# A change to a kernel

A Trainium2 kernel in Tile. Each change is traced through the code before it is run; then its result is given, and at the end why.

## The inputs

From the reference program:

~~~python
D_MODEL = 2048
BATCH = 1
SEQ = 512
DEPTH = 1
DEC_BATCH = 8
DEC_SEQ = 1
PAST_LEN = 2048
PAGE_SIZE = 128
N_HEADS = 8
N_KV_HEADS = 2
HEAD_DIM = 128
Q_PER_KV = N_HEADS // N_KV_HEADS
ATTN_WIDTH = N_HEADS * HEAD_DIM
KV_WIDTH = N_KV_HEADS * HEAD_DIM
IDX_HEADS = 16
IDX_DIM = 128
TOPK_MAX = 256
Q_BLOCK = 128
GMLP_WIDTH = 1024
GMLP_GROUPS = 8
GMLP_GROUP_DIM = GMLP_WIDTH // GMLP_GROUPS
CHUNK = 128
RMS_EPS = 1e-6
LN_EPS = 1e-5
SPLIT_SIZES = (ATTN_WIDTH, KV_WIDTH, KV_WIDTH, IDX_HEADS * IDX_DIM, IDX_HEADS, IDX_DIM, ATTN_WIDTH,
               GMLP_WIDTH, GMLP_WIDTH, GMLP_WIDTH, D_MODEL, D_MODEL)
IN_WIDTH = sum(SPLIT_SIZES)
kernel_name = "dsa_gmlp_gated_hybrid_step"
_first_inputs = setup_inputs
_narrow_inputs = setup_inputs
~~~

The reference program's inputs, by name, type and shape:

~~~text
x_prompt: float32 [1, 512, 2048]
x_sample: float32 [8, 1, 2048]
cache_k: float32 [1, 160, 128, 2, 128]
cache_v: float32 [1, 160, 128, 2, 128]
cache_k_idx: float32 [1, 160, 128, 128]
page_table: int32 [8, 16]
norm_in_g: float32 [1, 2048]
w_in: float32 [1, 2048, 11920]
w_proj_a: float32 [1, 1024, 2048]
w_proj_b: float32 [1, 1024, 2048]
w_out: float32 [1, 2048, 2048]
ln_g: float32 [1, 1024]
ln_b: float32 [1, 1024]
w_spatial: float32 [1, 8, 128, 128]
b_spatial: float32 [1, 8, 128]
norm_f_g: float32 [2048]
~~~

## The kernel

This version passes the check below. Parts that the changes do not touch are left out, as marked.

~~~python
from concourse import mybir
import concourse.bass as bass
import concourse.tile as tile
from concourse.masks import make_identity
from concourse._compat import with_exitstack
F32 = mybir.dt.float32
F32R = mybir.dt.float32r
I32 = mybir.dt.int32
U32 = mybir.dt.uint32
AF = mybir.ActivationFunctionType
ALU = mybir.AluOpType
AX = mybir.AxisListType
P = 128
D = 2048
NS = 8
S = 512
T = NS + S
HALF = T // 2
KT = D // P
NB = S // P
HD = 128
NIH = 16
GW = 1024
PAST = 2048
NPAGE = 16
TOPS = 256
TOPP = 128
C_Q, C_K, C_V, C_QI, C_WI, C_KI = 0, 1024, 1280, 1536, 3584, 3600
C_ZA, C_U, C_VB, C_ZB, C_GA, C_GB = 3728, 4752, 5776, 6800, 7824, 9872
SCALE = HD ** -0.5
WSCALE = (NIH ** -0.5) * (HD ** -0.5)
NEG = -1.0e30
GONE = -3.0e38
SLOTS = 37
LOOK = 2
GA_AHEAD = 4
NQI = T - P
DVE_SHARE = 0.9
DVE_MOST = 6000.0
def pos(c):
    return (c - 1) % NB
def off(c):
    return NS + P * pos(c)
@with_exitstack
def kernel_body(
    ctx, tc, x_prompt, x_sample, cache_k, cache_v, cache_k_idx, page_table, norm_in_g, w_in,
    w_proj_a, w_proj_b, w_out, ln_g, ln_b, w_spatial, b_spatial, norm_f_g,
    y_prompt, y_sample, new_k_p, new_v_p, new_ki_p, new_k_s, new_v_s, new_ki_s, new_gv_s,
):
    nc = tc.nc
    V = {"dve": 0.0, "credit": 0.0}
    class Counted:
        def __getattr__(self, name):
            f = getattr(nc.vector, name)
            def g(out, *a, **k):
# ... lines 56 to 58 left out
                if name in ("match_replace", "max_index"):
                    n = a[0].shape[-1] if name == "match_replace" else a[1].shape[-1]
                    n = max(n, out.shape[-1])
                elif name in ("max", "bn_stats", "tensor_reduce"):
                    src = k.get("in_", a[0] if a else None)
                    n = 1
                    for d in src.shape[1:]:
                        n *= d
                V["dve"] += 66 + n * (0.6 if name in ("tensor_scalar", "tensor_copy") else 1.042)
                return f(out, *a, **k)
            return g
    vec = Counted()
    const = ctx.enter_context(tc.tile_pool(name="const", bufs=1))
    hpool = ctx.enter_context(tc.tile_pool(name="hpool", bufs=1))
    wraw = ctx.enter_context(tc.tile_pool(name="wraw", bufs=3))
    wspl = ctx.enter_context(tc.tile_pool(name="wspl", bufs=LOOK + 1))
    pools = {}
    dram = ctx.enter_context(tc.tile_pool(name="scratch", bufs=1, space=bass.MemoryType.DRAM))
    psm = ctx.enter_context(tc.tile_pool(name="psm", bufs=2, space=bass.MemoryType.PSUM))
    pss = ctx.enter_context(tc.tile_pool(name="pss", bufs=4, space=bass.MemoryType.PSUM))
    ctx.enter_context(tc.manual_schedule())
    xp = x_prompt[0]
    xs = x_sample.rearrange("b o d -> (b o) d")
    yp = y_prompt[0]
    ys = y_sample.rearrange("b o d -> (b o) d")
    w_in2 = w_in[0]
    def TT(name, shape=(P, T), dt=F32):
        return pools["t"].tile(list(shape), dt, tag="t", name=name)
    def SB(name, shape=(P, 512)):
        return pss.tile(list(shape), F32, tag="s", name=name)
    def f32(ap):
        return ap.bitcast(F32)
    def mm3(out, ah, al, bh, bl, start, stop):
        nc.tensor.matmul(out, lhsT=ah, rhs=bh, start=start, stop=False)
        nc.tensor.matmul(out, lhsT=ah, rhs=bl, start=False, stop=False)
        nc.tensor.matmul(out, lhsT=al, rhs=bh, start=False, stop=stop)
    def sub(out, a, b):
        vec.tensor_tensor(out, a, b, op=ALU.subtract)
    def add(out, a, b):
        vec.tensor_tensor(out, a, b, op=ALU.add)
    def mul(out, a, b):
        vec.tensor_tensor(out, a, b, op=ALU.mult)
    def hilo(hi, lo, src):
        nc.scalar.activation(hi, src, AF.Copy)
        sub(lo, src, f32(hi))
    def halves(t):
        return t.rearrange("p (a n) -> p a n", a=2)
    ident = const.tile([P, P], F32, name="ident")
    make_identity(nc, ident)
    cbias = const.tile([P, P], F32, name="cbias")
    nc.gpsimd.memset(cbias, 0.0)
    nc.gpsimd.affine_select(out=cbias, in_=cbias, compare_op=ALU.is_ge, fill=NEG, base=0,
                            pattern=[[-1, P]], channel_multiplier=1)
    gT = const.tile([P, KT], F32, name="gT")
    newt = const.tile([P, 16], F32, name="newt")
    def rsqrt(r, v):
        n, w = v.shape
        nc.scalar.activation(r, v, AF.Sqrt)
        vec.reciprocal(r, r)
        t = newt[:n, :w]
        if w == 1:
            vec.scalar_tensor_tensor(t, r, v, r, op0=ALU.mult, op1=ALU.mult)
        else:
            mul(t, r, r)
            mul(t, t, v)
        vec.tensor_scalar(t, t, -0.5, 1.5, op0=ALU.mult, op1=ALU.add)
        mul(r, r, t)
    groups = []
    def group(ap, col, nk, rhs, evacs, cuts=((0, HALF), (HALF, T))):
        groups.append((ap, col, nk, rhs, evacs, cuts))
    hT_hi = hpool.tile([P, KT, T], F32R, name="hT_hi")
    hT_lo = hpool.tile([P, KT, T], F32R, name="hT_lo")
    def rhs_h(k):
        return hT_hi[:, k, :], hT_lo[:, k, :]
    raws = []
    chunks = []
    raw_tiles = {}
    spl_tiles = {}
    state = {"raw": 0, "ps": None}
    def build():
        for ap, col, nk, rhs, evacs, cuts in groups:
            r0 = len(raws)
            for kc in range(nk // 8):
                raws.append((ap, col, kc))
            for u in range(2):
                for kc in range(nk // 8):
                    chunks.append(dict(raw=r0 + kc, u=u, kc=kc, first=kc == 0, last=kc == nk // 8 - 1,
                                       free=u == 1, rhs=rhs, evac=evacs[u], cuts=cuts))
    def load_raw(halved=False):
        r = state["raw"]
        if r >= len(raws):
            return
        ap, col, kc = raws[r]
        t = wraw.tile([P, 8, 256], F32, name="raw")
        src = ap[kc * 1024:(kc + 1) * 1024, col:col + 256].rearrange("(k p) c -> p k c", p=P)
        for c0, c1 in ((0, P), (P, 2 * P)) if halved else ((0, 2 * P),):
            nc.sync.dma_start(t[:, :, c0:c1], src[:, :, c0:c1])
        raw_tiles[r] = t
        state["raw"] = r + 1
    def split(i):
        if i >= len(chunks):
            return
        ch = chunks[i]
        src = raw_tiles[ch["raw"]][:, :, ch["u"] * P:(ch["u"] + 1) * P]
        hi = wspl.tile([P, 8, P], F32R, name="whi")
        lo = wspl.tile([P, 8, P], F32R, name="wlo")
        for k in range(0, 8, 2 if i == 0 else 8):
            e = k + (2 if i == 0 else 8)
            hilo(hi[:, k:e], lo[:, k:e], src[:, k:e])
        spl_tiles[i] = (hi, lo)
        if ch["free"]:
            del raw_tiles[ch["raw"]]
            load_raw()
    def main_chunk(i, hook=None):
        ch = chunks[i]
        if ch["first"]:
            state["ps"] = psm.tile([P, 2, 512], F32, name="pm")
        ps = state["ps"]
        hi, lo = spl_tiles.pop(i)
        for k in range(8):
            kt = ch["kc"] * 8 + k
            if hook is not None:
                hook(kt)
            rh, rl = ch["rhs"](kt)
            for j, (w, a) in enumerate(((hi, rh), (hi, rl), (lo, rh))):
                for h, (t0, t1) in enumerate(ch["cuts"]):
                    nc.tensor.matmul(ps[:, h, :t1 - t0], lhsT=w[:, k, :], rhs=a[:, t0:t1],
                                     start=(ch["first"] and k == 0 and j == 0),
                                     stop=(ch["last"] and k == 7 and j == 2))
        return ps
    jobs, back = [], []
    def start(gen):
        jobs.append(gen)
    qsi = const.tile([P, NS, NIH], F32, name="qsi")
    qs = const.tile([P, NS, 8], F32, name="qs")
    zs = const.tile([P, 8, NS], F32, name="zs")
    wrow = const.tile([P, NB, NIH], F32, name="wrow")
    wrow_s = const.tile([NS, NIH], F32, name="wrow_s")
    kiTs = const.tile([P, NS], F32, name="kiTs")
    row = const.tile([NS, PAST + 1], F32, name="row")
    idxu = const.tile([NS, TOPS], U32, name="idxu")
    ridx = const.tile([P, 2, NS], I32, name="ridx")
    newm = const.tile([P, 2, NS], I32, name="newm")
    pt8 = const.tile([NS, NPAGE], I32, name="pt8")
    kidx_ix = const.tile([P, NS, 4], I32, name="kidx_ix")
    wsd = dram.tile([1, NS * NIH], F32, name="wsd")
    srd = dram.tile([NS, PAST], F32, name="srd")
    kd = dram.tile([NS, 256], F32, name="kd")
    vd = dram.tile([NS, 256], F32, name="vd")
    mixd = dram.tile([KT, P, T], F32, name="mixd")
    evacs_of = {}
    ob, oa = {}, {}
    def lz(name, *a):
        return lambda ps: evacs_of[name](*a)(ps)
    for j in range(0, 16, 2):
        group(w_in2, C_QI + j * P, KT, rhs_h, [lz("evac_qi", j), lz("evac_qi", j + 1)], ((0, NQI),))
    for kind, col in (("k", C_K), ("v", C_V)):
        group(w_in2, col, KT, rhs_h, [lz("evac_kv", kind, 0), lz("evac_kv", kind, 1)])
    for j in range(0, 8, 2):
        group(w_in2, C_VB + j * P, KT, rhs_h, [lz("evac_vb", j), lz("evac_vb", j + 1)])
    for j4 in (0, 4):
        for j in (j4, j4 + 2):
            group(w_in2, C_U + j * P, KT, rhs_h, [lz("evac_u", j), lz("evac_u", j + 1)])
        for j in (j4, j4 + 2):
            group(w_in2, C_ZB + j * P, KT, rhs_h, [lz("evac_zb", j), lz("evac_zb", j + 1)])
    for j in range(0, 16, 2):
        group(w_in2, C_GB + j * P, KT, rhs_h, [lz("evac_g", ("b", j)), lz("evac_g", ("b", j + 1))])
        group(w_proj_b[0], j * P, 8, lambda k: ob[k], [lz("evac_yb", j), lz("evac_yb", j + 1)])
    for j in range(0, 8, 2):
        group(w_in2, C_Q + j * P, KT, rhs_h, [lz("evac_q", j), lz("evac_q", j + 1)])
    for j in range(0, 8, 2):
        group(w_in2, C_ZA + j * P, KT, rhs_h, [lz("evac_za", j), lz("evac_za", j + 1)])
    ga = [(w_in2, C_GA + j * P, KT, rhs_h, [lz("evac_ga", j), lz("evac_ga", j + 1)]) for j in range(0, 16, 2)]
    ya = [(w_proj_a[0], j * P, 8, lambda k: oa[k], [lz("evac_ya", j), lz("evac_ya", j + 1)]) for j in range(0, 16, 2)]
    n = GA_AHEAD // 2
    order = ga[:n]
    for j in range(8):
        order.append(ya[j]) if j + n >= 8 else order.extend([ya[j], ga[j + n]])
    for g in order:
        group(*g)
    for j in range(0, 16, 2):
        group(w_out[0], j * P, KT, rhs_h, [lz("evac_out", j), lz("evac_out", j + 1)])
    build()
    sqw = const.tile([1, 1], F32, name="sqw")
    nc.scalar.activation(sqw, ident[:1, :1], AF.Sqrt)
    p0_cm = tc.tile_pool(name="rows", bufs=1)
    p0 = p0_cm.__enter__()
    xw = {}
    xst = p0.tile([NS, D], F32, name="xst")
    nc.sync.dma_start(xst, xs)
    for c in (1, 2, 3):
        xw[c] = p0.tile([P, D], F32, name=f"xw{c}")
        nc.sync.dma_start(xw[c], xp[c * P:(c + 1) * P])
        if c == 1:
            g16 = const.tile([KT, P], F32, name="g16")
            nc.sync.dma_start(g16, norm_in_g[0].rearrange("(k p) -> k p", p=P))
    load_raw(halved=True)
    load_raw()
    ptT = const.tile([NPAGE, NS], I32, name="ptT")
    nc.sync.dma_start(ptT, page_table.rearrange("b g -> g b"))
    nc.sync.dma_start(pt8, page_table)
    g16T = SB("g16T")
    nc.tensor.transpose(g16T[:, :KT], g16, ident[:KT, :KT])
    def kidx_rows_of():
        rhs9 = const.tile([NPAGE, NS + 1], F32, name="rhs9")
# ... lines 264 to 266 left out
        E16 = const.tile([NPAGE, P], F32, name="E16")
# ... lines 268 to 272 left out
        pcol = const.tile([P, 1], F32, name="pcol")
        nc.gpsimd.iota(pcol, pattern=[[0, 1]], base=0, channel_multiplier=1,
                       allow_small_or_imprecise_dtypes=True)
        q4 = const.tile([P, 4], F32, name="q4")
# ... lines 277 to 279 left out
        ps = SB("pgp")
        nc.tensor.matmul(ps[:, :NS + 1], lhsT=E16, rhs=rhs9, start=True, stop=True)
        yield
        seg4 = const.tile([P, 1], F32, name="seg4")
        vec.tensor_scalar(seg4, ps[:, NS:NS + 1], -32.0, None, op0=ALU.mult)
        vec.scalar_tensor_tensor(seg4, pcol, 4.0, seg4, op0=ALU.mult, op1=ALU.add)
        pg32 = const.tile([P, NS], F32, name="pg32")
        vec.tensor_scalar(pg32, ps[:, :NS], 32.0, seg4[:, 0:1], op0=ALU.mult, op1=ALU.add)
        vec.tensor_tensor(kidx_ix, pg32.unsqueeze(2).to_broadcast([P, NS, 4]),
                          q4.unsqueeze(1).to_broadcast([P, NS, 4]), op=ALU.add)
    ss = const.tile([P, 5, 2], F32, name="ss")
    rstd = const.tile([P, 5], F32, name="rstd")
    var = const.tile([P, 5], F32, name="var")
    junk = p0.tile([P, D], F32, name="junk")
    def square_sum(x, n, out):
        nc.scalar.activation(junk[:n], x, AF.Square, accum_out=out)
    def finish_stats(c, n, s):
        vec.tensor_scalar(var[:n, c:c + 1], s, 1.0 / D, 1e-6, op0=ALU.mult, op1=ALU.add)
        rsqrt(rstd[:n, c:c + 1], var[:n, c:c + 1])
    def row_tile(c, q):
        return xw[c][:, q * 512:(q + 1) * 512]
    def h_cols(ps, c0, c1, k):
        nc.scalar.activation(hT_hi[:, k, c0:c1], ps, AF.Copy, scale=gT[:, k:k + 1])
        vec.scalar_tensor_tensor(hT_lo[:, k, c0:c1], ps, gT[:, k:k + 1], f32(hT_hi[:, k, c0:c1]),
                                 op0=ALU.mult, op1=ALU.subtract)
    square_sum(xst, NS, ss[:NS, 4, 0:1])
    finish_stats(4, NS, ss[:NS, 4, 0:1])
    vec.tensor_scalar(xst, xst, rstd[:NS, 4:5], None, op0=ALU.mult)
    psx = SB("xsT", (P, KT, NS))
    for k in range(KT):
        nc.tensor.transpose(psx[:, k, :], xst[:, k * P:(k + 1) * P], ident[:NS, :NS])
    for c in (1, 2, 3):
        square_sum(xw[c], P, ss[:, c, 0:1])
        finish_stats(c, P, ss[:, c, 0:1])
        if c == 1:
            nc.scalar.activation(gT, g16T[:, :KT], AF.Copy)
        for q in range(4):
            vec.tensor_scalar(row_tile(c, q), row_tile(c, q), rstd[:, c:c + 1], None, op0=ALU.mult)
        if c == 1:
            xsg = const.tile([P, KT, NS], F32, name="xsg")
            mul(xsg, psx, gT.unsqueeze(2).to_broadcast([P, KT, NS]))
            hilo(hT_hi[:, :, 0:NS], hT_lo[:, :, 0:NS], xsg)
    def h_tile(k):
        if k >= KT:
            return
        ps = SB("xT")
        for c in (1, 2, 3):
            nc.tensor.transpose(ps[:, pos(c) * P:(pos(c) + 1) * P], xw[c][:, k * P:(k + 1) * P], ident)
        h_cols(ps[:, :3 * P], off(1), off(0), k)
    def first_block():
        x0 = [TT("x0", (P, 512)) for _ in range(4)]
        for q in range(4):
            nc.sync.dma_start(x0[q], xp[0:P, q * 512:(q + 1) * 512])
        yield
        jk = TT("jk", (P, 512))
        s4 = const.tile([P, 4], F32, name="s4")
        for q in range(4):
            nc.scalar.activation(jk, x0[q], AF.Square, accum_out=s4[:, q:q + 1])
        vec.tensor_reduce(ss[:, 0, 0:1], in_=s4, axis=AX.X, op=ALU.add)
        finish_stats(0, P, ss[:, 0, 0:1])
        for q in range(4):
            vec.tensor_scalar(x0[q], x0[q], rstd[:, 0:1], None, op0=ALU.mult)
        yield
        for k0 in range(0, KT, 4):
            ps = SB("x0T")
            for k in range(4):
                nc.tensor.transpose(ps[:, k * P:(k + 1) * P], x0[k0 // 4][:, k * P:(k + 1) * P], ident)
            yield
            for k in range(4):
                h_cols(ps[:, k * P:(k + 1) * P], off(0), T, k0 + k)
        start(wiki())
    wk_raw = []
    def load_wiki():
        for j in range(6):
            n = min(3, KT - 3 * j)
            t = TT("wkr", (P, n, 144))
            nc.sync.dma_start(t, w_in2[j * 384:j * 384 + n * P, C_WI:C_WI + 144].rearrange(
                "(k p) c -> p k c", p=P))
            wk_raw.append(t)
    def wiki():
# ... lines 360 to 365 left out
        yield
        def window(off):
            ps = SB("wkp")
            for k in range(KT):
                hi, lo = wk[k // 3]
                mm3(ps[:, :144], hT_hi[:, k, off:off + P], hT_lo[:, k, off:off + P],
                    hi[:, k % 3, :], lo[:, k % 3, :], k == 0, k == KT - 1)
            return ps
        kirow = TT("kirow", (P, NB, HD))
        kisr = TT("kisr", (NS, HD))
        def evac(c, ps):
            nc.scalar.activation(wrow[:, c, :], ps[:, :NIH], AF.Copy, scale=WSCALE)
            vec.tensor_copy(kirow[:, c, :], ps[:, NIH:144])
        p1, p2 = window(off(1)), window(off(2))
# ... lines 380 to 388 left out
        pt = SB("kiT")
# ... lines 390 to 403 left out
    qix = {}
    def evac_qi(h):
        def f(ps):
            hi, lo = TT("qih", (P, NQI), F32R), TT("qil", (P, NQI), F32R)
            hilo(hi, lo, ps[:, 0, :NQI])
            nc.scalar.activation(qsi[:, :, h], ps[:, 0, :NS], AF.Copy)
            qix[h] = (hi, lo)
        return f
# ... lines 412 to 441 left out
    def prompt_top():
        for b in (1, 2, 3):
            add(acc[b][:, P * b:], acc[b][:, P * b:], cbias)
        top = const.tile([P, NB, 8], F32, name="top")
        for _ in range(TOPP // 8):
            for b in (3, 2, 1):
                vec.max(top[:, b, :], acc[b])
                vec.match_replace(acc[b], top[:, b, :], acc[b], GONE)
                yield
        for b in (1, 2, 3):
            vec.tensor_scalar(acc[b], acc[b], GONE, NEG, op0=ALU.not_equal, op1=ALU.mult)
# ... lines 453 to 455 left out
    def gather_kidx(i):
        if i >= len(pieces):
            return
        b, q = pieces[i]
        t = TT("kg", (P, 512))
        nc.gpsimd.indirect_dma_start(
            out=t, out_offset=None, in_=kidx_rows,
            in_offset=bass.IndirectOffsetOnAxis(ap=kidx_ix[:, b, q:q + 1], axis=0))
        kg[i] = t
# ... lines 465 to 526 left out
    def sample_top():
        tops = const.tile([NS, 8], F32, name="tops")
        for r in range(TOPS // 8):
            ix = idxu[:, r * 8:(r + 1) * 8]
            for op in range(3):
                if op == 0:
                    vec.max(tops, row)
                elif op == 1:
                    vec.max_index(ix, tops, row)
                else:
                    vec.match_replace(row, tops, row, GONE)
                yield
        dl = const.tile([NS, NPAGE], F32, name="dl")
        io = const.tile([NS, NPAGE], F32, name="io")
        nc.gpsimd.iota(io, pattern=[[1, NPAGE]], base=0, channel_multiplier=0,
                       allow_small_or_imprecise_dtypes=True)
        dd = const.tile([NS, NPAGE], F32, name="dd")
        vec.tensor_copy(dl, pt8)
        sub(dl, dl, io)
        vec.tensor_scalar(dl, dl, 128.0, None, op0=ALU.mult)
        vec.tensor_copy(dd, dl)
        sub(dd[:, 1:], dl[:, 1:], dl[:, :NPAGE - 1])
        idf = TT("idf", (NS, TOPS))
        new = TT("new", (NS, TOPS))
        rf = TT("rf", (NS, TOPS))
        hot = TT("hot", (NS, TOPS))
        vec.tensor_copy(idf, idxu)
        vec.tensor_scalar(new, idf, float(PAST) - 0.5, None, op0=ALU.is_gt)
        vec.tensor_scalar(idf, idf, float(PAST - 1), None, op0=ALU.min)
        yield
        for j in range(NPAGE):
            vec.tensor_scalar(hot, idf, 128.0 * j - 0.5, dd[:, j:j + 1], op0=ALU.is_gt, op1=ALU.mult)
            add(rf, idf if j == 0 else rf, hot)
            if j % 4 == 3:
                yield
        start(sample_rows(rf, new))
    def sample_rows(rf, new):
        pt = SB("ridp", (P, 4, NS))
        for hh in range(2):
            nc.tensor.transpose(pt[:, hh, :], rf[:, hh * P:(hh + 1) * P], ident[:NS, :NS])
            nc.tensor.transpose(pt[:, 2 + hh, :], new[:, hh * P:(hh + 1) * P], ident[:NS, :NS])
        yield
        vec.tensor_copy(ridx, pt[:, 0:2, :])
        vec.tensor_copy(newm, pt[:, 2:4, :])
        V["ridx"] = True
    kf, vrows = {}, {}
    kvs = {"k": const.tile([NS, 2, HD], F32, name="krow_s"), "v": const.tile([NS, 2, HD], F32, name="vrow_s")}
    def evac_kv(kind, j):
        def f(ps):
            t = TT("kvf", (P, T))
            nc.scalar.activation(halves(t), ps[:, :, :HALF], AF.Copy)
            if kind == "k":
                kf[j] = t
            start(kv_rows(kind, j, t))
        return f
    def kv_rows(kind, j, t):
        pt = SB("kvp")
        for c in range(NB):
            nc.tensor.transpose(pt[:, c * P:(c + 1) * P], t[:, off(c):off(c) + P], ident)
        yield
        r = TT("kvr", (P, NB, HD))
        vec.tensor_copy(r, pt.rearrange("p (c d) -> p c d", c=NB))
        out = (new_k_p if kind == "k" else new_v_p)[0, 0, :, j, :]
# ... lines 590 to 592 left out
        p2 = SB("kvs")
# ... lines 594 to 599 left out
    G = {}
    def gmlp_setup():
# ... lines 602 to 628 left out
        ones = const.tile([1, P], F32, name="ones1")
# ... lines 630 to 634 left out
        G["w00"] = const.tile([P, 8], F32, name="w00")
        vec.tensor_copy(G["w00"], p0[:, :8])
    vr, vsr = {}, [None, None]
    stats = const.tile([P, NB, 8, 6], F32, name="stats")
    stats_s = const.tile([NS, 8, 6], F32, name="stats_s")
    mv = const.tile([P, 5, 2], F32, name="mv")
    lrs = const.tile([P, 5], F32, name="lrs")
    vnTs = const.tile([P, 8, NS], F32, name="vnTs")
    pre, tz = {}, {}
    def evac_vb(g):
        def f(ps):
            t = TT("vbf", (P, T))
            nc.scalar.activation(halves(t), ps[:, :, :HALF], AF.Gelu)
            start(vb_rows(g, t))
        return f
    def vb_rows(g, t):
        pt = SB("vbp")
        for c in range(NB):
            nc.tensor.transpose(pt[:, c * P:(c + 1) * P], t[:, off(c):off(c) + P], ident)
        p2 = SB("vbs")
        nc.tensor.transpose(p2[:NS, :P], t[:, :NS], ident)
        yield
        if g % 4 == 0:
            vsr[g // 4] = TT("vsr", (NS, 512))
        vr[g] = TT("vr", (P, NB, P))
        nc.scalar.activation(vr[g], pt.rearrange("p (c d) -> p c d", c=NB), AF.Copy)
        sl = vsr[g // 4][:, (g % 4) * P:(g % 4 + 1) * P]
        vec.tensor_copy(sl, p2[:NS, :P])
        for c in range(NB):
            vec.bn_stats(stats[:, c, g, :], vr[g][:, c, :])
        vec.bn_stats(stats_s[:, g, :], sl)
        if g == 7:
            yield
            for c in range(NB):
                vec.bn_aggr(mv[:, c, :], stats[:, c, :, :])
            nc.gpsimd.memset(mv[:, 4, :], 1.0)
            vec.bn_aggr(mv[:NS, 4, :], stats_s)
            vec.tensor_scalar(var, mv[:, :, 1], 1e-5, None, op0=ALU.add)
            rsqrt(lrs, var)
            yield
            for a in range(2):
                vec.tensor_scalar(vsr[a], vsr[a], mv[:NS, 4, 0:1], lrs[:NS, 4:5],
                                        op0=ALU.subtract, op1=ALU.mult)
                mul(vsr[a], vsr[a], G["lng"][a][:NS])
                add(vsr[a], vsr[a], G["lnb"][a][:NS])
                nc.gpsimd.dma_start(new_gv_s[0, :, 0, a * 512:(a + 1) * 512], vsr[a])
            p3 = SB("vnTp", (P, 8, NS))
            for k in range(8):
                nc.tensor.transpose(p3[:, k, :], vsr[k // 4][:, (k % 4) * P:(k % 4 + 1) * P], ident[:NS, :NS])
            yield
            vec.tensor_copy(vnTs, p3)
            for k in range(8):
                for c in range(NB):
                    vec.tensor_scalar(vr[k][:, c, :], vr[k][:, c, :], mv[:, c, 0:1], lrs[:, c:c + 1],
                                            op0=ALU.subtract, op1=ALU.mult)
                gsl = slice((k % 4) * P, (k % 4 + 1) * P)
                mul(vr[k], vr[k], G["lng"][k // 4][:, gsl].unsqueeze(1).to_broadcast([P, NB, P]))
                add(vr[k], vr[k], G["lnb"][k // 4][:, gsl].unsqueeze(1).to_broadcast([P, NB, P]))
                G["vn"] = k + 1
                if k % 2 == 1:
                    yield
    def evac_u(g):
        def f(ps):
            t = TT("uf", (P, T))
            nc.scalar.activation(halves(t), ps[:, :, :HALF], AF.Gelu)
            pre[g] = t
            start(mixing(g))
        return f
    def mixing(g):
        while G.get("vn", 0) <= g or "w00" not in G:
            yield
        wT = G["wT"][g // 4][:, g % 4, :]
        pt = SB("mxp")
        for c in range(NB):
            nc.tensor.matmul(pt[:, pos(c) * P:(pos(c) + 1) * P], lhsT=vr[g][:, c, :], rhs=wT, start=True, stop=True)
        yield
        bs = G["bs"][g // 4][:, (g % 4) * P:(g % 4 + 1) * P]
        m = TT("mx", (P, T))
        vec.tensor_tensor(m[:, NS:].rearrange("p (c t) -> p c t", c=NB),
                                pt.rearrange("p (c t) -> p c t", c=NB),
                                bs.unsqueeze(1).to_broadcast([P, NB, P]), op=ALU.add)
        vec.tensor_scalar(m[:, :NS], vnTs[:, g, :], G["w00"][:, g:g + 1], bs[:, 0:1],
                                op0=ALU.mult, op1=ALU.add)
        mul(pre[g], pre[g], m)
        G[("pre", g)] = True
    def evac_zb(g):
        def f(ps):
            t = TT("zf", (P, T))
            nc.scalar.activation(halves(t), ps[:, :, :HALF], AF.Silu)
            tz[g] = t
            start(gate_b(g))
        return f
    def gate_b(g):
        while ("pre", g) not in G:
            yield
        t = tz.pop(g)
        mul(t, t, pre.pop(g))
        ob[g] = (TT("obh", (P, T), F32R), TT("obl", (P, T), F32R))
        hilo(ob[g][0], ob[g][1], t)
    sig = {}
    def evac_g(key):
        def f(ps):
            t = TT("sg", (P, T))
            nc.scalar.activation(halves(t), ps[:, :, :HALF], AF.Sigmoid)
            sig[key] = t
        return f
    def evac_yb(d):
        def f(ps):
            t = TT("yb", (P, T))
            vec.tensor_tensor(halves(t), ps[:, :, :HALF], halves(sig.pop(("b", d))), op=ALU.mult)
            nc.gpsimd.dma_start(mixd[d], t)
        return f
    oT = {}
    kv_cur = {}
    def kv_split(kv):
        kh, kl = TT("kTh", (P, S), F32R), TT("kTl", (P, S), F32R)
        hilo(kh[:, :P], kl[:, :P], kf[kv][:, off(0):])
        hilo(kh[:, P:], kl[:, P:], kf[kv][:, off(1):off(0)])
        vh, vl = TT("vh", (P, NB, HD), F32R), TT("vl", (P, NB, HD), F32R)
        hilo(vh, vl, vrows[kv])
        kv_cur[kv] = (kh, kl, vh, vl)
    def evac_q(h):
        def f(ps):
            if h % 4 == 0:
                kv_split(h // 4)
            hi, lo = TT("qh", (P, T), F32R), TT("ql", (P, T), F32R)
            nc.scalar.activation(halves(hi), ps[:, :, :HALF], AF.Copy, scale=SCALE)
            vec.scalar_tensor_tensor(halves(lo), ps[:, :, :HALF], SCALE, f32(halves(hi)),
                                           op0=ALU.mult, op1=ALU.subtract)
            vec.tensor_scalar(qs[:, :, h], ps[:, 0, :NS], SCALE, None, op0=ALU.mult)
            start(attend(h, hi, lo))
            if h == 7:
                start(sample_attend())
        return f
    def attend(h, qh, ql):
        kh, kl, vh, vl = kv_cur[h // 4]
        sA, sB, sC = SB("sA"), SB("sB"), SB("sC")
        at = {3: sA[:, :512], 2: sB[:, :384], 1: sC[:, :256], 0: sB[:, 384:512]}
# ... lines 773 to 779 left out
        mx = const.tile([P, 4], F32, name="mx4", bufs=2)
        sm = const.tile([P, 4], F32, name="sm4", bufs=2)
# ... lines 782 to 812 left out
    def evac_za(h):
        def f(ps):
            t = TT("za", (P, T))
            nc.scalar.activation(halves(t), ps[:, :, :HALF], AF.Silu)
            start(gate_a(h, t))
        return f
    def gate_a(h, t):
        while h not in oT:
            yield
        vec.tensor_copy(zs[:, h, :], t[:, :NS])
        mul(t[:, NS:], t[:, NS:], oT.pop(h))
        oa[h] = (TT("oah", (P, T), F32R), TT("oal", (P, T), F32R))
        hilo(oa[h][0][:, NS:], oa[h][1][:, NS:], t[:, NS:])
        V["za"] = V.get("za", 0) + 1
    krows = cache_k[0].rearrange("n s k d -> (n s) (k d)")
    vrows_c = cache_v[0].rearrange("n s k d -> (n s) (k d)")
    def sample_attend():
# ... lines 830 to 833 left out
        def gather(kind, b):
            t = TT(kind + "g", (P, 2, 256))
            for hh in range(2):
                nc.gpsimd.indirect_dma_start(
                    out=t[:, hh, :], out_offset=None, in_=krows if kind == "k" else vrows_c,
                    in_offset=bass.IndirectOffsetOnAxis(ap=ridx[:, hh, b:b + 1], axis=0))
            got[kind, b] = t
            if b % 2 == 0:
                u = TT(kind + "n", (P, 2, 256))
                nc.gpsimd.dma_start(u, (kd if kind == "k" else vd)[b:b + 2].rearrange(
                    "b c -> (b c)").partition_broadcast(P))
                bc[kind, b] = u
        def fixed(kind, b):
            t = got.pop((kind, b))
            vec.copy_predicated(t, newm[:, :, b:b + 1].to_broadcast([P, 2, 256]),
                                      bc[kind, b - b % 2][:, b % 2, :].unsqueeze(1).to_broadcast([P, 2, 256]))
            return t
# ... lines 851 to 886 left out
        pt = SB("srP")
# ... lines 888 to 890 left out
        m = const.tile([64, 1], F32, name="sm_m")
        l = const.tile([64, 1], F32, name="sm_l")
        pr = TT("sprob", (64, 256))
        vec.tensor_reduce(m, in_=pt[:64, :256], axis=AX.X, op=ALU.max)
# ... lines 895 to 898 left out
        p2 = SB("spT", (P, 2, 64))
# ... lines 900 to 924 left out
    def load_part(d):
        if d < KT:
            part[d] = TT("part", (P, T))
            nc.gpsimd.dma_start(part[d], mixd[d])
    def evac_ga(d):
        f0 = evac_g(("a", d))
        def f(ps):
            f0(ps)
            if d == 2:
                load_part(0)
                load_part(1)
            if d == KT - 1:
                start(mix_split())
        return f
    def evac_ya(d):
        def f(ps):
            t = TT("mixt", (P, T))
            vec.tensor_tensor(halves(t), ps[:, :, :HALF], halves(sig.pop(("a", d))), op=ALU.mult)
            add(t, t, part.pop(d))
            mix[d] = t
            load_part(d + 2)
        return f
    def mix_split():
        d = 0
        while d < KT:
            n = 0
            while d in mix and n < 4:
                hilo(hT_hi[:, d, :], hT_lo[:, d, :], mix.pop(d))
                d += 1
                n += 1
            if d < KT:
                yield
        yield from load_x()
    xr = {}
    def load_x():
        for q in range(4):
            xr["g", q] = TT("gf", (P, 512))
            nc.gpsimd.dma_start(xr["g", q], norm_f_g[q * 512:(q + 1) * 512].partition_broadcast(P))
            for c in range(NB):
                xr[c, q] = TT("xr", (P, 512))
                nc.gpsimd.dma_start(xr[c, q], xp[c * P:(c + 1) * P, q * 512:(q + 1) * 512])
            xr[4, q] = TT("xrs", (NS, 512))
            nc.gpsimd.dma_start(xr[4, q], xs[:, q * 512:(q + 1) * 512])
            if q % 2 == 1:
                yield
    fss = const.tile([P, 5, KT], F32, name="fss")
    nc.gpsimd.memset(fss, 0.0)
    def evac_out(d):
        def f(ps):
            t = TT("of", (P, T))
            nc.scalar.activation(halves(t), ps[:, :, :HALF], AF.Copy)
            start(out_rows(d, t))
        return f
    def out_rows(d, t):
        pt = SB("outp")
        for c in range(NB):
            nc.tensor.transpose(pt[:, c * P:(c + 1) * P], t[:, off(c):off(c) + P], ident)
        p2 = SB("outs")
        nc.tensor.transpose(p2[:NS, :P], t[:, :NS], ident)
        yield
        q, o = d // 4, (d % 4) * P
        junk = TT("junk6", (P, P))
        for c in range(5):
            n = P if c < 4 else NS
            x = xr[c, q][:, o:o + P]
            add(x, x, pt[:, c * P:(c + 1) * P] if c < 4 else p2[:NS, :P])
            nc.scalar.activation(junk[:n], x, AF.Square, accum_out=fss[:n, c, d:d + 1])
            nc.gpsimd.tensor_tensor(x, x, xr["g", q][:n, o:o + P], op=ALU.mult)
    def finish():
        r = const.tile([P, 5], F32, name="frs")
        vec.tensor_reduce(var, in_=fss, axis=AX.X, op=ALU.add)
        vec.tensor_scalar(var, var, 1.0 / D, 1e-6, op0=ALU.mult, op1=ALU.add)
        rsqrt(r, var)
        i = 0
        for c in range(5):
            n = P if c < 4 else NS
            for q in range(4):
                x = xr[c, q]
                if i % 3 == 1:
                    nc.scalar.activation(x, x, AF.Copy, scale=r[:n, c:c + 1])
                else:
                    vec.tensor_scalar(x, x, r[:n, c:c + 1], None, op0=ALU.mult)
                dst = yp[c * P:(c + 1) * P] if c < 4 else ys
                (nc.sync if i % 2 == 0 else nc.scalar).dma_start(dst[:, q * 512:(q + 1) * 512], x)
                i += 1
    evacs_of.update(evac_qi=evac_qi, evac_kv=evac_kv, evac_vb=evac_vb, evac_u=evac_u, evac_zb=evac_zb, evac_g=evac_g, evac_yb=evac_yb, evac_q=evac_q, evac_za=evac_za, evac_ga=evac_ga, evac_ya=evac_ya, evac_out=evac_out)
    load_raw()
    for i in range(LOOK):
        split(i)
    h_tile(0)
    h_tile(1)
    pending = []
    def slot_ns(i):
        return 24 * sum((t1 - t0) / 2.4 + 2.8 for t0, t1 in chunks[i]["cuts"])
    for i in range(len(chunks)):
        split(i + LOOK)
        for f, ps in pending:
            f(ps)
        pending = []
        ps = main_chunk(i, (lambda kt: h_tile(kt + 2)) if i < 2 else None)
        if chunks[i]["last"]:
            pending.append((chunks[i]["evac"], ps))
        if i == 1:
            p0_cm.__exit__(None, None, None)
            tpool = ctx.enter_context(tc.tile_pool(name="tpool", bufs=SLOTS))
            pools["t"] = tpool
            load_wiki()
            start(first_block())
# ... lines 1033 to 1039 left out
        V["dve"] = 0.0
        while back and V["credit"] > 0:
            if next(back[0], 0) == 0:
                back.pop(0)
            V["credit"] -= V["dve"]
            V["dve"] = 0.0
    for f, ps in pending:
        f(ps)
    while jobs:
        for j in list(jobs):
            if next(j, 0) == 0:
                jobs.remove(j)
    finish()
_INS = ["x_prompt", "x_sample", "cache_k", "cache_v", "cache_k_idx", "page_table", "norm_in_g", "w_in",
        "w_proj_a", "w_proj_b", "w_out", "ln_g", "ln_b", "w_spatial", "b_spatial", "norm_f_g"]
_OUTS = [(1, 512, 2048), (8, 1, 2048), (1, 1, 512, 2, 128), (1, 1, 512, 2, 128), (1, 1, 512, 128),
         (1, 8, 1, 2, 128), (1, 8, 1, 2, 128), (1, 8, 1, 128), (1, 8, 1, 1024)]
def kernel(**inputs):
# ... lines 1058 to 1064 left out
    for name in _INS:
        a = _np.ascontiguousarray(inputs[name])
        arrays[f"in_{name}_dram"] = a
        args.append(nc.dram_tensor(f"in_{name}_dram", a.shape, _mybir.dt.from_np(a.dtype), kind="ExternalInput").ap())
    for i, shape in enumerate(_OUTS):
        args.append(nc.dram_tensor(f"out_{i}_dram", shape, _mybir.dt.float32, kind="ExternalOutput").ap())
    with _tile.TileContext(nc) as tc:
        kernel_body(tc, *args)
    r = _run(nc, [arrays], core_ids=[0])
    return tuple(r.results[0][f"out_{i}_dram"] for i in range(len(_OUTS)))
~~~

## The check

Each version is built for the chip and then run in the instruction-level simulator with its race detector on. The run must end, and the outputs must be finite and agree with the reference within bounds. A version can fail by a data race, a semaphore race, a deadlock, NaN or inf, wrong values, a read of memory that it has not written, or a refusal by the build. The simulator fills memory that was never written with NaN and refuses most reads of bytes that still belong to an earlier tile. Tile gives a tile its slot at its first write; tiles of one tag take their slots in the order in which the code first writes them, while other ready work may be reordered; a deadlock over slots is found when the kernel is built. The race detector takes semaphore waits and drains, with what follows from them, as order. Queue order serves between TensorE's matmuls and transposes, except in the row-tile case below; on another engine it does not order a compute instruction's write after an earlier compute instruction's read, whatever the distance. It also counts as data races, when nothing orders them, two engines on one PSUM bank and 32-partition quadrant, reads included; two matmuls from different row tiles of one tiling mode into one bank and quadrant; and two Pool instructions in which different Q7 cores both read or both write the same 16 partitions, the cores being counted from each operand's start partition. A wait on an engine's compute instruction covers its earlier compute instructions. Most reads of SBUF or PSUM bytes last written under another tensor's name are refused, padding included.

## Change 1, to the kernel above

~~~diff
--- before.py
+++ after.py
@@ -31,10 +31,12 @@
 WSCALE = (NIH ** -0.5) * (HD ** -0.5)
 NEG = -1.0e30
 GONE = -3.0e38
-SLOTS = 37
+SLOTS = 33
 LOOK = 2
 GA_AHEAD = 4
 NQI = T - P
+TAIL = ((0, NS + 2 * P, 0, 0), (NS + 2 * P, NS + 3 * P, 1, 0), (NS + 3 * P, T, 1, P))
+TAIL_C = ((4, 1, 2), (3,), (0,))
 DVE_SHARE = 0.9
 DVE_MOST = 6000.0
 def pos(c):
@@ -71,7 +73,7 @@
     const = ctx.enter_context(tc.tile_pool(name="const", bufs=1))
     hpool = ctx.enter_context(tc.tile_pool(name="hpool", bufs=1))
     wraw = ctx.enter_context(tc.tile_pool(name="wraw", bufs=3))
-    wspl = ctx.enter_context(tc.tile_pool(name="wspl", bufs=LOOK + 1))
+    wspl = ctx.enter_context(tc.tile_pool(name="wspl", bufs=4))
     pools = {}
     dram = ctx.enter_context(tc.tile_pool(name="scratch", bufs=1, space=bass.MemoryType.DRAM))
     psm = ctx.enter_context(tc.tile_pool(name="psm", bufs=2, space=bass.MemoryType.PSUM))
@@ -124,8 +126,8 @@
         vec.tensor_scalar(t, t, -0.5, 1.5, op0=ALU.mult, op1=ALU.add)
         mul(r, r, t)
     groups = []
-    def group(ap, col, nk, rhs, evacs, cuts=((0, HALF), (HALF, T))):
-        groups.append((ap, col, nk, rhs, evacs, cuts))
+    def group(ap, col, nk, rhs, evacs, cuts=((0, HALF, 0, 0), (HALF, T, 1, 0)), tail=None):
+        groups.append((ap, col, nk, rhs, evacs, cuts, tail))
     hT_hi = hpool.tile([P, KT, T], F32R, name="hT_hi")
     hT_lo = hpool.tile([P, KT, T], F32R, name="hT_lo")
     def rhs_h(k):
@@ -136,14 +138,17 @@
     spl_tiles = {}
     state = {"raw": 0, "ps": None}
     def build():
-        for ap, col, nk, rhs, evacs, cuts in groups:
-            r0 = len(raws)
-            for kc in range(nk // 8):
+        for ap, col, nk, rhs, evacs, cuts, tail in groups:
+            r0, n = len(raws), nk // 8
+            for kc in range(n):
                 raws.append((ap, col, kc))
-            for u in range(2):
-                for kc in range(nk // 8):
-                    chunks.append(dict(raw=r0 + kc, u=u, kc=kc, first=kc == 0, last=kc == nk // 8 - 1,
-                                       free=u == 1, rhs=rhs, evac=evacs[u], cuts=cuts))
+            passes = [(None, cuts)] if tail is None else [(ci, (c,)) for ci, c in enumerate(tail)]
+            for ci, cs in passes:
+                for u in range(2):
+                    for kc in range(n):
+                        chunks.append(dict(
+                            raw=r0 + kc, u=u, kc=kc, first=kc == 0, last=kc == n - 1, rhs=rhs, cuts=cs,
+                            new=not ci, final=ci is None or ci == len(passes) - 1, ci=ci, evac=evacs[u]))
     def load_raw(halved=False):
         r = state["raw"]
         if r >= len(raws):
@@ -156,33 +161,35 @@
         raw_tiles[r] = t
         state["raw"] = r + 1
     def split(i):
-        if i >= len(chunks):
+        if i >= len(chunks) or not chunks[i]["new"]:
             return
         ch = chunks[i]
         src = raw_tiles[ch["raw"]][:, :, ch["u"] * P:(ch["u"] + 1) * P]
         hi = wspl.tile([P, 8, P], F32R, name="whi")
         lo = wspl.tile([P, 8, P], F32R, name="wlo")
-        for k in range(0, 8, 2 if i == 0 else 8):
-            e = k + (2 if i == 0 else 8)
+        for k in range(0, 8, 4 if i == 0 else 8):
+            e = k + (4 if i == 0 else 8)
             hilo(hi[:, k:e], lo[:, k:e], src[:, k:e])
-        spl_tiles[i] = (hi, lo)
-        if ch["free"]:
+        spl_tiles[ch["raw"], ch["u"]] = (hi, lo)
+        if ch["u"] == 1:
             del raw_tiles[ch["raw"]]
             load_raw()
     def main_chunk(i, hook=None):
         ch = chunks[i]
-        if ch["first"]:
-            state["ps"] = psm.tile([P, 2, 512], F32, name="pm")
-        ps = state["ps"]
-        hi, lo = spl_tiles.pop(i)
+        if ch["first"] and ch["new"]:
+            state["ps", ch["u"]] = psm.tile([P, 2, 512], F32, name="pm")
+        ps = state["ps", ch["u"]]
+        hi, lo = spl_tiles[ch["raw"], ch["u"]]
+        if ch["final"]:
+            del spl_tiles[ch["raw"], ch["u"]]
         for k in range(8):
             kt = ch["kc"] * 8 + k
             if hook is not None:
                 hook(kt)
             rh, rl = ch["rhs"](kt)
             for j, (w, a) in enumerate(((hi, rh), (hi, rl), (lo, rh))):
-                for h, (t0, t1) in enumerate(ch["cuts"]):
-                    nc.tensor.matmul(ps[:, h, :t1 - t0], lhsT=w[:, k, :], rhs=a[:, t0:t1],
+                for t0, t1, bank, o in ch["cuts"]:
+                    nc.tensor.matmul(ps[:, bank, o:o + t1 - t0], lhsT=w[:, k, :], rhs=a[:, t0:t1],
                                      start=(ch["first"] and k == 0 and j == 0),
                                      stop=(ch["last"] and k == 7 and j == 2))
         return ps
@@ -209,9 +216,9 @@
     evacs_of = {}
     ob, oa = {}, {}
     def lz(name, *a):
-        return lambda ps: evacs_of[name](*a)(ps)
+        return lambda *b: evacs_of[name](*a)(*b)
     for j in range(0, 16, 2):
-        group(w_in2, C_QI + j * P, KT, rhs_h, [lz("evac_qi", j), lz("evac_qi", j + 1)], ((0, NQI),))
+        group(w_in2, C_QI + j * P, KT, rhs_h, [lz("evac_qi", j), lz("evac_qi", j + 1)], ((0, NQI, 0, 0),))
     for kind, col in (("k", C_K), ("v", C_V)):
         group(w_in2, col, KT, rhs_h, [lz("evac_kv", kind, 0), lz("evac_kv", kind, 1)])
     for j in range(0, 8, 2):
@@ -237,7 +244,8 @@
     for g in order:
         group(*g)
     for j in range(0, 16, 2):
-        group(w_out[0], j * P, KT, rhs_h, [lz("evac_out", j), lz("evac_out", j + 1)])
+        group(w_out[0], j * P, KT, rhs_h, [lz("evac_out", j), lz("evac_out", j + 1)],
+              tail=TAIL if j == 14 else None)
     build()
     sqw = const.tile([1, 1], F32, name="sqw")
     nc.scalar.activation(sqw, ident[:1, :1], AF.Sqrt)
@@ -248,7 +256,9 @@
     nc.sync.dma_start(xst, xs)
     for c in (1, 2, 3):
         xw[c] = p0.tile([P, D], F32, name=f"xw{c}")
-        nc.sync.dma_start(xw[c], xp[c * P:(c + 1) * P])
+        for a in range(2):
+            cols = slice(a * (D // 2), (a + 1) * (D // 2))
+            nc.sync.dma_start(xw[c][:, cols], xp[c * P:(c + 1) * P, cols])
         if c == 1:
             g16 = const.tile([KT, P], F32, name="g16")
             nc.sync.dma_start(g16, norm_in_g[0].rearrange("(k p) -> k p", p=P))
@@ -292,7 +302,9 @@
     var = const.tile([P, 5], F32, name="var")
     junk = p0.tile([P, D], F32, name="junk")
     def square_sum(x, n, out):
-        nc.scalar.activation(junk[:n], x, AF.Square, accum_out=out)
+        for a in range(2):
+            cols = slice(a * (D // 2), (a + 1) * (D // 2))
+            nc.scalar.activation(junk[:n, cols], x[:, cols], AF.Square, accum_out=out[:, a:a + 1])
     def finish_stats(c, n, s):
         vec.tensor_scalar(var[:n, c:c + 1], s, 1.0 / D, 1e-6, op0=ALU.mult, op1=ALU.add)
         rsqrt(rstd[:n, c:c + 1], var[:n, c:c + 1])
@@ -302,19 +314,21 @@
         nc.scalar.activation(hT_hi[:, k, c0:c1], ps, AF.Copy, scale=gT[:, k:k + 1])
         vec.scalar_tensor_tensor(hT_lo[:, k, c0:c1], ps, gT[:, k:k + 1], f32(hT_hi[:, k, c0:c1]),
                                  op0=ALU.mult, op1=ALU.subtract)
-    square_sum(xst, NS, ss[:NS, 4, 0:1])
+    square_sum(xst, NS, ss[:NS, 4, :])
+    add(ss[:NS, 4, 0:1], ss[:NS, 4, 0:1], ss[:NS, 4, 1:2])
     finish_stats(4, NS, ss[:NS, 4, 0:1])
     vec.tensor_scalar(xst, xst, rstd[:NS, 4:5], None, op0=ALU.mult)
     psx = SB("xsT", (P, KT, NS))
     for k in range(KT):
         nc.tensor.transpose(psx[:, k, :], xst[:, k * P:(k + 1) * P], ident[:NS, :NS])
     for c in (1, 2, 3):
-        square_sum(xw[c], P, ss[:, c, 0:1])
+        square_sum(xw[c], P, ss[:, c, :])
+        add(ss[:, c, 0:1], ss[:, c, 0:1], ss[:, c, 1:2])
         finish_stats(c, P, ss[:, c, 0:1])
         if c == 1:
             nc.scalar.activation(gT, g16T[:, :KT], AF.Copy)
-        for q in range(4):
-            vec.tensor_scalar(row_tile(c, q), row_tile(c, q), rstd[:, c:c + 1], None, op0=ALU.mult)
+        if c < 3:
+            vec.tensor_scalar(xw[c], xw[c], rstd[:, c:c + 1], None, op0=ALU.mult)
         if c == 1:
             xsg = const.tile([P, KT, NS], F32, name="xsg")
             mul(xsg, psx, gT.unsqueeze(2).to_broadcast([P, KT, NS]))
@@ -322,6 +336,8 @@
     def h_tile(k):
         if k >= KT:
             return
+        if k % 4 == 0:
+            vec.tensor_scalar(row_tile(3, k // 4), row_tile(3, k // 4), rstd[:, 3:4], None, op0=ALU.mult)
         ps = SB("xT")
         for c in (1, 2, 3):
             nc.tensor.transpose(ps[:, pos(c) * P:(pos(c) + 1) * P], xw[c][:, k * P:(k + 1) * P], ident)
@@ -678,6 +694,7 @@
                 mul(vsr[a], vsr[a], G["lng"][a][:NS])
                 add(vsr[a], vsr[a], G["lnb"][a][:NS])
                 nc.gpsimd.dma_start(new_gv_s[0, :, 0, a * 512:(a + 1) * 512], vsr[a])
+            yield
             p3 = SB("vnTp", (P, 8, NS))
             for k in range(8):
                 nc.tensor.transpose(p3[:, k, :], vsr[k // 4][:, (k % 4) * P:(k % 4 + 1) * P], ident[:NS, :NS])
@@ -691,8 +708,7 @@
                 mul(vr[k], vr[k], G["lng"][k // 4][:, gsl].unsqueeze(1).to_broadcast([P, NB, P]))
                 add(vr[k], vr[k], G["lnb"][k // 4][:, gsl].unsqueeze(1).to_broadcast([P, NB, P]))
                 G["vn"] = k + 1
-                if k % 2 == 1:
-                    yield
+                yield
     def evac_u(g):
         def f(ps):
             t = TT("uf", (P, T))
@@ -957,6 +973,7 @@
         yield from load_x()
     xr = {}
     def load_x():
+        nc.scalar.activation(sqw, ident[:1, :1], AF.Sqrt)
         for q in range(4):
             xr["g", q] = TT("gf", (P, 512))
             nc.gpsimd.dma_start(xr["g", q], norm_f_g[q * 512:(q + 1) * 512].partition_broadcast(P))
@@ -970,60 +987,75 @@
     fss = const.tile([P, 5, KT], F32, name="fss")
     nc.gpsimd.memset(fss, 0.0)
     def evac_out(d):
-        def f(ps):
+        def f(ps, ci=None):
             t = TT("of", (P, T))
-            nc.scalar.activation(halves(t), ps[:, :, :HALF], AF.Copy)
-            start(out_rows(d, t))
+            if ci is None:
+                nc.scalar.activation(halves(t), ps[:, :, :HALF], AF.Copy)
+                start(out_rows(d, t, (0, 1, 2, 3, 4), 0))
+            else:
+                t0, t1, bank, o = TAIL[ci]
+                nc.scalar.activation(t[:, t0:t1], ps[:, bank, o:o + t1 - t0], AF.Copy)
+                start(out_rows(d, t, TAIL_C[ci], ci))
         return f
-    def out_rows(d, t):
+    def out_rows(d, t, cs, ci):
         pt = SB("outp")
-        for c in range(NB):
-            nc.tensor.transpose(pt[:, c * P:(c + 1) * P], t[:, off(c):off(c) + P], ident)
-        p2 = SB("outs")
-        nc.tensor.transpose(p2[:NS, :P], t[:, :NS], ident)
-        yield
+        for c in cs:
+            if c < 4:
+                nc.tensor.transpose(pt[:, c * P:(c + 1) * P], t[:, off(c):off(c) + P], ident)
+        if 4 in cs:
+            p2 = SB("outs")
+            nc.tensor.transpose(p2[:NS, :P], t[:, :NS], ident)
+        if d < KT - 1:
+            yield
         q, o = d // 4, (d % 4) * P
-        junk = TT("junk6", (P, P))
-        for c in range(5):
+        junk6 = TT("junk6", (P, P))
+        for c in cs:
             n = P if c < 4 else NS
             x = xr[c, q][:, o:o + P]
             add(x, x, pt[:, c * P:(c + 1) * P] if c < 4 else p2[:NS, :P])
-            nc.scalar.activation(junk[:n], x, AF.Square, accum_out=fss[:n, c, d:d + 1])
-            nc.gpsimd.tensor_tensor(x, x, xr["g", q][:n, o:o + P], op=ALU.mult)
-    def finish():
-        r = const.tile([P, 5], F32, name="frs")
-        vec.tensor_reduce(var, in_=fss, axis=AX.X, op=ALU.add)
-        vec.tensor_scalar(var, var, 1.0 / D, 1e-6, op0=ALU.mult, op1=ALU.add)
-        rsqrt(r, var)
-        i = 0
-        for c in range(5):
+            nc.scalar.activation(junk6[:n], x, AF.Square, accum_out=fss[:n, c, d:d + 1])
+            (vec if d == KT - 1 else nc.gpsimd).tensor_tensor(x, x, xr["g", q][:n, o:o + P], op=ALU.mult)
+        if d == KT - 1:
+            finish(cs, ci)
+    frs = const.tile([P, 5], F32, name="frs")
+    def finish(cs, ci):
+        for c in sorted(cs):
             n = P if c < 4 else NS
+            v, r = var[:n, c:c + 1], frs[:n, c:c + 1]
+            vec.tensor_reduce(v, in_=fss[:n, c, :], axis=AX.X, op=ALU.add)
+            vec.tensor_scalar(v, v, 1.0 / D, 1e-6, op0=ALU.mult, op1=ALU.add)
+            rsqrt(r, v)
+            dst = yp[c * P:(c + 1) * P] if c < 4 else ys
             for q in range(4):
                 x = xr[c, q]
-                if i % 3 == 1:
-                    nc.scalar.activation(x, x, AF.Copy, scale=r[:n, c:c + 1])
+                if q % 2 == 1:
+                    nc.scalar.activation(x, x, AF.Copy, scale=r)
                 else:
-                    vec.tensor_scalar(x, x, r[:n, c:c + 1], None, op0=ALU.mult)
-                dst = yp[c * P:(c + 1) * P] if c < 4 else ys
-                (nc.sync if i % 2 == 0 else nc.scalar).dma_start(dst[:, q * 512:(q + 1) * 512], x)
-                i += 1
+                    vec.tensor_scalar(x, x, r, None, op0=ALU.mult)
+                (nc.scalar if q % 2 == 1 and c == 0 else nc.sync).dma_start(dst[:, q * 512:(q + 1) * 512], x)
     evacs_of.update(evac_qi=evac_qi, evac_kv=evac_kv, evac_vb=evac_vb, evac_u=evac_u, evac_zb=evac_zb, evac_g=evac_g, evac_yb=evac_yb, evac_q=evac_q, evac_za=evac_za, evac_ga=evac_ga, evac_ya=evac_ya, evac_out=evac_out)
     load_raw()
-    for i in range(LOOK):
-        split(i)
     h_tile(0)
+    split(0)
     h_tile(1)
+    def hook(kt):
+        if kt == 3:
+            split(1)
+        if kt == 6:
+            split(2)
+        h_tile(kt + 2)
     pending = []
     def slot_ns(i):
-        return 24 * sum((t1 - t0) / 2.4 + 2.8 for t0, t1 in chunks[i]["cuts"])
+        return 24 * sum((t1 - t0) / 2.4 + 2.8 for t0, t1, _, _ in chunks[i]["cuts"])
     for i in range(len(chunks)):
-        split(i + LOOK)
-        for f, ps in pending:
-            f(ps)
+        if i:
+            split(i + LOOK)
+        for f, a in pending:
+            f(*a)
         pending = []
-        ps = main_chunk(i, (lambda kt: h_tile(kt + 2)) if i < 2 else None)
+        ps = main_chunk(i, hook if i < 2 else None)
         if chunks[i]["last"]:
-            pending.append((chunks[i]["evac"], ps))
+            pending.append((chunks[i]["evac"], (ps,) if chunks[i]["ci"] is None else (ps, chunks[i]["ci"])))
         if i == 1:
             p0_cm.__exit__(None, None, None)
             tpool = ctx.enter_context(tc.tile_pool(name="tpool", bufs=SLOTS))
@@ -1043,13 +1075,12 @@
                 back.pop(0)
             V["credit"] -= V["dve"]
             V["dve"] = 0.0
-    for f, ps in pending:
-        f(ps)
+    for f, a in pending:
+        f(*a)
     while jobs:
         for j in list(jobs):
             if next(j, 0) == 0:
                 jobs.remove(j)
-    finish()
 _INS = ["x_prompt", "x_sample", "cache_k", "cache_v", "cache_k_idx", "page_table", "norm_in_g", "w_in",
         "w_proj_a", "w_proj_b", "w_out", "ln_g", "ln_b", "w_spatial", "b_spatial", "norm_f_g"]
 _OUTS = [(1, 512, 2048), (8, 1, 2048), (1, 1, 512, 2, 128), (1, 1, 512, 2, 128), (1, 1, 512, 128),
~~~

### Trace

1. The diff, in its order.
 - `SLOTS` goes 37 to 33. This is the `bufs` of pool `tpool`, whose only tag is "t".
 - `TAIL` and `TAIL_C` are new: token ranges, PSUM bank and offset, and row blocks.
 - `wspl` goes from 3 to 4 slots for each of whi and wlo.
 - `group`, `build` and `main_chunk` take 4-tuple cuts and up to three passes. Splits are keyed (raw, u), and `psm` tiles are held per u.
 - `split(0)` uses steps of 4. `lz` passes several arguments. The last w_out group gets `tail=TAIL`.
 - The `xw` loads and `square_sum` work in two halves, using both columns of `ss`. Scaling of xw[3] moves into `h_tile`.
 - `vb_rows` has more yields. `load_x` repeats the `sqw` activation.
 - `evac_out`, `out_rows` and `finish` work per pass. The start-up calls `split(1)` and `split(2)` move into `hook`.

2. Space. whi and wlo are [P, 8, 128] in 4 bytes, 4096 B each. One more slot of each adds 8192 B. Four fewer "t" slots of T*4 = 2080 B remove 8320 B. The net change is -128 B before padding, so there is no evident growth.

3. Start-up splits. Is chunk 1 split before `main_chunk(1)`? Chunk 0 has kt 0..7; `hook(3)` calls `split(1)` and `hook(6)` calls `split(2)`. Chunk 2 is raw 0, u=1, so it deletes raw 0 and loads raw 3, and slot reuse waits for the reads of raw 0. Chunk 1 has kt 8..15, so the hook does not repeat a split. Iteration 0 skips its split, and iteration 1 issues `split(3)`. Each key is written once before use.

4. xw[3] scaling. `h_tile(0)`, (4), (8) and (12) each scale quarter k//4 before the transposes of columns k*128. `h_tile(0)` runs before the loop, and `hook` calls up to 17, of which 16 and 17 return. Every quarter is scaled once, ahead of its reads. The half sums write `ss[..., 0]` and `[..., 1]`, and the added `add` reads both. Block 0 still writes its column 0 in `first_block`. This part is sound.

5. Tail PSUM. Tail units 0 and 1 each hold one `psm` tile of two banks, which fits `bufs=2`. Pass 0 fills bank 0, columns 0..263. Pass 1 fills bank 1, 0..127. Pass 2 fills bank 1, 128..255. Does the pass 2 start flag harm pass 1? The Trainium skill's "PSUM — Partial Sum Buffer" says a first matmul clears bits of the whole bank, not data. The group of pass 1 is already complete, so its values stay. Its evacuation is emitted before pass 2 of the same unit, and Tile orders accesses to one bank within a tensor.

6. Tail weights. Four (raw, u) pairs stay live over three passes, in four slots of each tag. The fourth split is emitted at the second tail chunk, needing the slot of the chunk just before the tail, whose matmuls precede. Nothing new is split afterwards. No cycle appears.

7. Tail rows. off(1)=8, off(2)=136, off(3)=264, off(0)=392, so (4,1,2), (3), (0) match columns 0..263, 264..391 and 392..519. Unwritten columns of "of" are not read. For d=15 `finish` needs d=14's second step. d=14 is started two chunks earlier; the stepping of `jobs` inside the loop is in left-out lines. Nothing printed breaks it.

8. Slots of tag "t". Do 33 cover the largest set live at once? Take the final weave: GA_AHEAD // 2 = 2, so the order is ga0, ga1, ya0, ga2, ya1, ga3, ..., ya5, ga7, ya6, ya7. Each group evacuates two tiles.

9. First trips: after ga0 and ga1, sig holds a0..a3. Parts 0 and 1 are loaded at `evac_ga(2)`. `evac_ya(0)` writes mix[0], pops sig a0 and part[0], and loads part[2]. So sig falls by one, part stays at 2, and mix rises by one. `mix` is emptied only by `mix_split`, started under `if d == KT - 1` in `evac_ga`, because ga still reads hT.

10. Middle trip, after ya2 and ga4: mix holds 0..5 (6), sig a6..a9 (4), part 6 and 7 (2). The `oa` pairs are 8 heads times two tiles, 16, and every ya group reads all eight through `oa[k]`; ya7 is their last reader. The total is 28.

11. Last trip, at `evac_ga(15)`. ya0 to ya5 have been evacuated, so mix holds 0..11: 12 tiles. sig holds a12, a13, a14 and now needs a15: 4. part holds 12 and 13: 2. oa holds 16. The sum is 12 + 4 + 2 + 16 = 34 tiles. The former 37 slots cover it; 33 do not. Left-out attention code could only add to this total, since none of these four dictionaries loses an entry before its printed consumer.

12. Can one of the 33 holders be released without sig a15 being written?
 - mix 0..11: their readers are the `hilo` calls of `mix_split`, first written after a15. Their Copy is on ScalarE, the engine of the a15 Sigmoid. The skill's "TensorE: Matmul & The Clock Gate" gives that engine's queue as strict FIFO, so the Copy cannot pass the Sigmoid.
 - sig a12, sig a13 and parts 12, 13: read by `evac_ya(12)` and (13). `evac_ya(12)` writes a new "mixt" tile first, behind a15 in the tag's order.
 - sig a14: read by `evac_ya(14)`, later still.
 - oa: freed only after ya7's matmuls.

13. Could TensorE run ahead to ya7? `psm` has two slots. ga7 u=1 holds one until the a15 Sigmoid reads it. ya6 u=0 takes the other, and its evacuation needs a "t" slot behind a15. ya6 u=1 then has no PSUM slot, so ya7 is never reached and oa stays held. The cycle closes: a15 waits for a slot, and every slot waits on something after a15.

14. Other places. The repeated `sqw` write touches only an unread one-element tile. The per-block `finish` reads `fss[:n, c, :]`, zeroed once and written for d 0..15, and writes its own columns of `var` and `frs`. The extra yields in `vb_rows` delay `G["vn"]`; `mixing` polls for it. These show no earlier fault.

15. Weighing. The riskiest-looking new access, the pass 2 writes into bank 1, closes on completed groups and tile ordering. The slot shortage, 34 needed against 33, follows from printed code alone and holds on every schedule. It should be found when the kernel is built, before any value is computed. The forecast is a deadlock over slots of tag "t" at the allocation of sig ("a", 15).

Verdict before the run: it deadlocks (chance of passing: 4 in 100).

### Result

The version deadlocked.

~~~text
DeadlockException: Deadlock detected!
Tile raw_14235 (needed by I-14236, InstDMACopy from kernel.py::160) is waiting for a slot of tag 'raw' (without tag= or offset=, a tile's tag is its name) of pool 'wraw' (bufs=3); all of that tag's slots are held by raw_13949, raw_14009, raw_14118.
Tile sg_14172 (needed by I-14173, InstActivation from kernel.py::754) is waiting for a slot of tag 't' of pool 'tpool' (bufs=33); all of that tag's slots are held by mixt_12211, mixt_12271, mixt_12547, mixt_12607, mixt_12883, mixt_12943, mixt_13219, mixt_13279, mixt_13555, mixt_13615, mixt_13891, mixt_13951, oah_10715, oah_10912, oah_11079, oah_11210, oah_11380, oah_11515, oah_11630, oah_11745, oal_10716, oal_10913, oal_11080, oal_11211, oal_11381, oal_11516, oal_11631, oal_11746, part_13894, part_13954, sg_13727, sg_13836, sg_14063.
Tile pm_14242 (needed by I-14243, InstMatmult from kernel.py::192) is waiting for a slot of tag 'pm' (without tag= or offset=, a tile's tag is its name) of pool 'psm' (bufs=2); all of that tag's slots are held by pm_14065, pm_14174.
If the tiles on a line above must be live at the same time, raise bufs= for their tag or give some of them another tag.
  line 1102, in kernel: with _tile.TileContext(nc) as tc:
~~~

## Trying a fix

Steps 11 to 13 found it: `sg_14172` is sig a15, and the 33 holders are 12 `mixt`, 16 `oah`/`oal`, 2 `part` and 3 `sg`. `pm_14065` waits for that Sigmoid and `pm_14174` is ya6's; `pm_14242` and `raw_14235` wait behind. Some `mix` tiles can be released before a15 is written.

~~~diff
--- before.py
+++ after.py
@@ -946,10 +946,12 @@
         f0 = evac_g(("a", d))
         def f(ps):
+            if d == KT - 1:
+                ms = mix_split()
+                next(ms)
+                start(ms)
             f0(ps)
             if d == 2:
                 load_part(0)
                 load_part(1)
-            if d == KT - 1:
-                start(mix_split())
         return f
     def evac_ya(d):
~~~

All ga matmuls are already emitted at `evac_ga(15)`, so the first step may overwrite hT rows 0 to 3. It frees four `mixt` tiles before a15: 30 live after it, at most 31 through the ya evacuations even without another step. No slot or byte is added. `load_x` later holds 24 tiles, leaving nine. The remaining risk is a race or value fault in the tail or start-up, which the build failure kept from running. Chance of passing: 87 in 100.

The patched version passed the check.

The run confirms the cure: freeing four `mixt` tiles ahead of a15 lets the build finish, and the tail and start-up code passed with it. It was not run on a chip. `SLOTS = 33` and the rest of the change stay. The price is in the order: the a15 Sigmoid, which frees a `pm` slot, is now written behind four ScalarE Copies. The printed code shows no other place to mend.

## Why change 1 failed

The rule comes from the message: a tile that needs a slot cannot get one while every holder's release stands behind that tile's own write. The first kernel had the same weave, with `mix_split` started after `f0(ps)` had written sig a15. Its 37 slots left three spare there and protected these lines. The change took that margin without moving the consumer forward.

On a chip. The build stops while the instructions are being ordered, so no program exists and nothing reaches a chip.

The trace in hindsight. The forecast was right. Step 11 decided it, and the message lists exactly its holders. Step 13 named the PSUM side correctly. Step 12's ground for "the Copy cannot pass the Sigmoid" is weak: a hardware queue's FIFO does not say which order the build chooses. The result settles that doubt, since all twelve mixt tiles were still held. Step 7 rested partly on left-out lines that step `jobs`. The failing build computed no value, but the patched version keeps the code of steps 3 to 7 and passed, which bears them out together. No second fault showed.

To carry over. When a change lowers `bufs` of a tag shared by many tiles, count the tiles held at the last write before their consumer is started, across every dictionary that holds them, and compare that sum, the new tile included, with the new `bufs`.
